# Convolution and HGRN mixer block followed by a routed 32-expert feed-forward layer

A Trainium2 kernel in Tile, and a series of changes to it. Each change is traced through the code, then its result is given.

The kernel first computes modulation vectors and normalised input, then runs a 31-tap convolution branch and an HGRN branch whose projections use weights split into high and low F32R parts. It merges both into the residual `x2`, routes each of 256 tokens to four of 32 experts, and loops over the experts in pairs: `hot_tokens` builds one-hot tiles, `gather` collects up to 64 tokens per expert, two layers run on TensorE, and `scatter` accumulates into the four PSUM banks of `acc`. Conditional blocks treat experts with more than 64 tokens, and `reload()` runs the remaining rounds. Weights stream through the 21 slots of `big`, short-lived tiles come from tag `t` of `med`, PSUM tiles from eight banks of `psp`, and all semaphores follow from the tile accesses.

## The inputs

The reference program's inputs, by name, type and shape:

~~~text
x: float32 [1, 256, 1024]
c: float32 [1, 1024]
w_ada: float32 [1, 1024, 6144]
b_ada: float32 [1, 6144]
g_mix: float32 [1, 1024]
w_in: float32 [1, 1024, 8192]
conv_dw: float32 [1, 31, 1024]
conv_dw_bias: float32 [1, 1024]
conv_ln_g: float32 [1, 1024]
conv_ln_b: float32 [1, 1024]
w_conv_out: float32 [1, 1024, 1024]
lb_param: float32 [2, 1024]
hgrn_norm_g: float32 [1, 128]
w_hgrn_out: float32 [1, 1024, 1024]
w_out: float32 [1, 1024, 1024]
g_ffn: float32 [1, 1024]
w_router: float32 [1, 1024, 32]
b_router: float32 [1, 32]
w1: float32 [1, 32, 1024, 2048]
b1: float32 [1, 32, 2048]
w2: float32 [1, 32, 1024, 1024]
b2: float32 [1, 32, 1024]
g_final: float32 [1024]
~~~

## The kernel

This version passes the check below. Parts that the changes do not touch are left out, as marked.

~~~python
from contextlib import ExitStack, contextmanager
import numpy as np
import concourse.bass as bass
import concourse.tile as tile
from concourse import mybir
from concourse._compat import with_exitstack
F32 = mybir.dt.float32
F32R = mybir.dt.float32r
BF16 = mybir.dt.bfloat16
I32 = mybir.dt.int32
AF = mybir.ActivationFunctionType
ALU = mybir.AluOpType
PSUM = bass.MemoryType.PSUM
P = 128
T = 256
NT = T // P
D = 1024
KT = D // P
E = 32
FF = 1024
CAP = 64
CONV_K = 31
HEADS = 8
TOP_K = 4
ALPHA = 1.702
LIMIT = 7.0
EPS = 1e-6
NSLOT = 21
N_FIRST = 3
RELOAD_AFTER = 13
X2_AT = 16
SECTIONS = (1, 2, 3, 0)
MOD_AT = [6 + (3 * i) // 2 for i in range(16)]
MOD_EXTRA = {}
KEEP_MOD = 4
KEEP_IN = [3] * 32
for _n, _k in ((8, 1), (10, 2), (11, 1), (15, 1), (16, 1), (20, 1), (24, 2), (25, 2), (26, 1), (28, 2), (29, 1)):
    KEEP_IN[_n] += _k
TAPS = [13] * 12 + [6] * 10 + [12] * 10
LN_FROM = 25
KEEP_OUT = 4
E_RUN = E
PR_GMIX = 0
PR_SH1 = 8
PR_SC1 = 16
PR_DWB = 24
PR_LNG = 32
PR_LNB = 40
PR_LB = 48
PR_NG = 64
PR_C = 65
PR_GFFN = 73
PR_DW = 81
PR_COLS = PR_DW + KT * CONV_K
CO_ID = 0
CO_TRI = 128
CO_IOTA = 256
CO_MASK = 384
N_MASK = 6
CO_SEL4 = CO_MASK + N_MASK * 32
CO_SELB = CO_SEL4 + 1
CO_LIM = CO_SELB + 3
CO_COLS = CO_LIM + E
N_EARLY = 3
IN_ORDER = (
    [b for i in range(4) for b in (i, 4 + i)]
    + [8, 9, 12, 13, 10, 11, 14, 15]
    + [16, 17, 18, 19]
    + [20, 21, 22, 23]
    + [24, 25, 26, 27, 28, 29, 30, 31]
)
@with_exitstack
def block_kernel(ctx, tc, xT_d, x_d, prm_d, con_d, wada0_d, wada_d, bada_d, gfin_d, win_d, wco_d, who_d, wo_d,
                 wr_d, br_d, w1_d, b12_d, w2_d, out_d):
    nc = tc.nc
    fix = ctx.enter_context(tc.tile_pool(name="fix", bufs=1))
    big = ctx.enter_context(tc.tile_pool(name="big", bufs=NSLOT))
    med = ctx.enter_context(tc.tile_pool(name="med", bufs=10))
    sml = ctx.enter_context(tc.tile_pool(name="sml", bufs=1))
    psp = ctx.enter_context(tc.tile_pool(name="psp", bufs=8, space=PSUM))
    live = [0]
    def slot(shape, name, dt=F32):
        live[0] += 1
        assert live[0] <= NSLOT, name
        return big.tile(shape, dt, tag="s", name=name)
    def free(n=1):
        live[0] -= n
    reused = {}
    def temp(name, dt=F32):
        return reused[name] if reused else med.tile([P, 512], dt, tag="t", name=name)
    def bank(name):
        return reused[name] if reused else psp.tile([P, 512], F32, tag="ps", name=name)
    pending = []
    loaded = {}
    def queue(key, shape, src, into=None):
        pending.append((key, shape, src, into))
    def load():
        key, shape, src, into = pending.pop(0)
        t = into if into is not None else slot(shape, "w_" + "_".join(map(str, key)))
        nc.sync.dma_start(out=t, in_=src)
        loaded[key] = t
    def pump(keep):
        while pending and live[0] < NSLOT - keep:
            load()
    def fetch(key):
        while key not in loaded:
            load()
        return loaded.pop(key)
    def queue_blocks(nm, src, blocks):
        for b in blocks:
            queue((nm, b), [P, KT, 256], src[b])
    br = fix.tile([32, E], F32, name="br")
    wr = med.tile([P, KT, E], F32, tag="owt", bufs=3, name="wr")
    b12 = fix.tile([96, 3, FF], BF16, name="b12")
    hots = fix.tile([96, E], BF16, name="hots")
    bada = temp("bada")[:32, :]
    def ada_chunks():
        for j in SECTIONS:
            for k2 in range(4):
                yield ("ada", j, k2), [P, 2, D], wada_d[k2 * 2 * P:(k2 + 1) * 2 * P, j * D:(j + 1) * D].rearrange(
                    "(k p) n -> p k n", p=P)
    chunks = ada_chunks()
# ... lines 123 to 131 left out
    queue_blocks("ho", who_d, range(4))
    queue(("b12",), [96, FF], b12_d)
    queue(("wr",), None, wr_d, wr)
    queue(("br",), None, br_d, br)
    queue_blocks("co", wco_d, range(4))
    queue(("x",), [P, NT, D], x_d.rearrange("(t p) d -> p t d", p=P))
# ... lines 138 to 143 left out
    queue(("gfin",), [P, D], gfin_d.partition_broadcast(P))
    xT = slot([P, KT, T], "xT")
    nc.sync.dma_start(out=xT, in_=xT_d.rearrange("(k p) t -> p k t", p=P))
    prm = fix.tile([P, PR_COLS], F32, name="prm")
    nc.scalar.dma_start(out=prm, in_=prm_d)
    con = fix.tile([P, CO_COLS], F32, name="con")
    nc.scalar.dma_start(out=con, in_=con_d)
    pump(9)
    ident = con[:, CO_ID:CO_ID + P]
    tri = con[:, CO_TRI:CO_TRI + P]
    iota = con[:, CO_IOTA:CO_IOTA + P]
    masks = con[:, CO_MASK:CO_SEL4].bitcast(I32).rearrange("p (m j) -> p m j", m=N_MASK)
    sel4 = con[:, CO_SEL4:CO_SEL4 + 1]
    selb = [con[:, CO_SELB + b:CO_SELB + b + 1] for b in range(2)]
    ones = fix.tile([P, P], F32, name="ones")
    nc.vector.memset(ones, 1.0)
    eps = fix.tile([P, 1], F32, name="eps")
    nc.vector.memset(eps, EPS)
    def rsqrt_mean(dst, src, n):
        nc.scalar.activation(dst, src, AF.Sqrt, bias=eps[:dst.shape[0]], scale=1.0 / n)
        nc.vector.reciprocal(out=dst, in_=dst)
    csig = sml.tile([P, KT], F32, name="csig")
    nc.scalar.activation(csig, prm[:, PR_C:PR_C + KT], AF.Sigmoid)
    nc.vector.tensor_tensor(out=csig, in0=csig, in1=prm[:, PR_C:PR_C + KT], op=ALU.mult)
    cact = med.tile([P, KT, 32], F32, tag="owt", bufs=3, name="cact")
    nc.vector.tensor_copy(cact, csig.unsqueeze(2).to_broadcast([P, KT, 32]))
    lbp = prm[:, PR_LB:PR_LB + 16].rearrange("p (l k) -> p l k", l=2)
    lbx = sml.tile([P, KT], F32, name="lbx")
    lbe = sml.tile([P, 2, KT], F32, name="lbe")
    lbv = fix.tile([P, 2, KT], F32, name="lbv")
    nc.vector.tensor_tensor(out=lbx, in0=lbp[:, 0, :], in1=lbp[:, 1, :], op=ALU.max)
    nc.vector.tensor_tensor(out=lbe, in0=lbp, in1=lbx.unsqueeze(1).to_broadcast([P, 2, KT]), op=ALU.subtract)
    nc.scalar.activation(lbe, lbe, AF.Exp)
    nc.vector.tensor_tensor(out=lbx, in0=lbe[:, 0, :], in1=lbe[:, 1, :], op=ALU.add)
    nc.vector.reciprocal(out=lbx, in_=lbx)
    nc.vector.tensor_tensor(out=lbv, in0=lbe, in1=lbx.unsqueeze(1).to_broadcast([P, 2, KT]), op=ALU.mult)
    def column_parts(src, name):
        part = bank(name + "p")
        for i in range(2):
            for g in range(4):
                nc.tensor.matmul(part[g * 32:(g + 1) * 32, :T], lhsT=ones[:, 0:32], rhs=src[:, 2 * g + i, :],
                                 start=i == 0, stop=i == 1)
        sb = temp(name + "s")
        nc.scalar.copy(out=sb[:, :T], in_=part[:, :T])
        return sb
    def column_total(sb, name):
        full = bank(name)
        nc.tensor.matmul(full[:, :T], lhsT=sel4.to_broadcast([P, P]), rhs=sb[:, :T], start=True, stop=True)
        return full[:, :T]
    xsq = slot([P, KT, T], "xsq")
# ... lines 194 to 199 left out
    sc1b = fix.tile([P, KT], F32, name="sc1b")
    nc.vector.tensor_scalar(out=sc1b, in0=prm[:, PR_SC1:PR_SC1 + KT], scalar1=1.0, scalar2=None, op0=ALU.add)
    sh1 = fix.tile([P, KT], F32, name="sh1")
    s1 = fix.tile([P, KT], F32, name="s1")
    hh = slot([P, KT, T], "hh", F32R)
    hl = slot([P, KT, T], "hl", F32R)
    def mod_first(kt):
        w = fetch(("ada0", kt))
        m = bank("mod0")
        for i in range(2):
            for g in range(4):
                nc.tensor.matmul(m[g * 32:(g + 1) * 32, :256], lhsT=cact[:, 2 * g + i, :], rhs=w[:, 2 * g + i, :],
                                 start=i == 0, stop=i == 1)
        free()
        sb = temp("mod0s")
        nc.scalar.copy(out=sb[:, :256], in_=m[:, :256])
        return sb
    def h_tile(kt, sb):
        mt = bank("mt")
        for i in range(2):
            nc.tensor.matmul(mt[:, i:i + 1], lhsT=sb[:, i * P:(i + 1) * P], rhs=sel4, start=True, stop=True)
        col = slice(kt, kt + 1)
        nc.vector.tensor_tensor(out=sh1[:, col], in0=mt[:, 0:1], in1=prm[:, PR_SH1 + kt:PR_SH1 + kt + 1], op=ALU.add)
        nc.vector.scalar_tensor_tensor(out=s1[:, col], in0=mt[:, 1:2], scalar=sc1b[:, col],
                                       in1=prm[:, PR_GMIX + kt:PR_GMIX + kt + 1], op0=ALU.add, op1=ALU.mult)
        nc.vector.tensor_scalar(out=xT[:, kt, :], in0=xT[:, kt, :], scalar1=s1[:, col], scalar2=sh1[:, col],
                                op0=ALU.mult, op1=ALU.add)
        nc.scalar.copy(out=hh[:, kt, :], in_=xT[:, kt, :])
        nc.vector.tensor_tensor(out=hl[:, kt, :], in0=xT[:, kt, :], in1=hh[:, kt, :].bitcast(F32), op=ALU.subtract)
    sh2 = fix.tile([P, KT], F32, name="sh2")
    g2 = fix.tile([P, KT], F32, name="g2")
    ga2 = fix.tile([P, 512], F32, name="ga2")
    ga1 = None
    def mod_section(j):
        nonlocal ga1
        m = bank(f"mod{j}")
        for k2 in range(4):
            w = fetch(("ada", j, k2))
            if k2 == 0:
                for b in range(2):
                    nc.tensor.matmul(m[b * 32:(b + 1) * 32, :],
                                     lhsT=ident[:32, 4 + 2 * j + b:5 + 2 * j + b].to_broadcast([32, 32]),
                                     rhs=bada, start=True, stop=False)
            for h in range(2):
                for b in range(2):
                    g = 2 * h + b
                    nc.tensor.matmul(m[g * 32:(g + 1) * 32, :], lhsT=cact[:, 2 * k2 + h, :],
                                     rhs=w[:, h, b * 512:(b + 1) * 512], start=h == 1 and k2 == 0, stop=k2 == 3)
            free()
            yield
        sb = temp(f"mods{j}")
        nc.scalar.copy(out=sb, in_=m)
        yield
        if j in (1, 2):
            mt = bank("mt")
            for kt in range(KT):
                nc.tensor.matmul(mt[:, kt:kt + 1], lhsT=sb[:, (kt % 4) * P:(kt % 4 + 1) * P], rhs=selb[kt // 4],
                                 start=True, stop=True)
            if j == 1:
                nc.vector.tensor_copy(sh2, mt[:, :KT])
            else:
                nc.vector.scalar_tensor_tensor(out=g2, in0=mt[:, :KT], scalar=1.0, in1=prm[:, PR_GFFN:PR_GFFN + KT],
                                               op0=ALU.add, op1=ALU.mult)
        elif j == 0:
            ga1 = slot([P, D], "ga1")
            for b in range(2):
                bb = bank("bb")
                nc.tensor.matmul(bb, lhsT=selb[b].to_broadcast([P, P]), rhs=sb, start=True, stop=True)
                nc.scalar.copy(out=ga1[:, b * 512:(b + 1) * 512], in_=bb)
        else:
            bb = bank("bb")
            for b in range(2):
                nc.tensor.matmul(bb[b * 64:(b + 1) * 64, :], lhsT=selb[b].to_broadcast([P, 64]), rhs=sb,
                                 start=True, stop=True)
            nc.scalar.copy(out=ga2, in_=bb)
        yield
    parts = {}
    def split_weight(key, eng):
        if key in parts:
            return
        w = fetch(key)
        wh = slot([P, KT, 256], "wh", F32R)
        wl = slot([P, KT, 256], "wl", F32R)
        for i in range(0, KT, 4):
            ks = slice(i, i + 4)
            nc.scalar.copy(out=wh[:, ks, :], in_=w[:, ks, :])
            (eng or nc.vector).tensor_tensor(out=wl[:, ks, :], in0=w[:, ks, :], in1=wh[:, ks, :].bitcast(F32), op=ALU.subtract)
        free()
        parts[key] = wh, wl
    units = [("in", b) for b in IN_ORDER] + [(nm, b) for nm in ("ho", "co", "wo") for b in range(4)]
    def split_unit(n):
        if n < len(units):
            split_weight(units[n], nc.vector if n < N_EARLY + 2 else nc.gpsimd)
    def split(src, name):
        h = slot([P, KT, T], name + "h", F32R)
        l = slot([P, KT, T], name + "l", F32R)
        for kt in range(KT):
            nc.scalar.copy(out=h[:, kt, :], in_=src[:, kt, :])
            nc.vector.tensor_tensor(out=l[:, kt, :], in0=src[:, kt, :], in1=h[:, kt, :].bitcast(F32), op=ALU.subtract)
        return h, l
    def prod_kt(out, kt, wh, wl, ah, al, cols, toks, tokens_out):
        pairs = ((wh, ah), (wh, al), (wl, ah)) if not tokens_out else ((wh, ah), (wl, ah), (wh, al))
        for i, (w, a) in enumerate(pairs):
            lt, rh = w[:, kt, cols], a[:, kt, toks]
            if tokens_out:
                lt, rh = rh, lt
            nc.tensor.matmul(out, lhsT=lt, rhs=rh, start=kt == 0 and i == 0, stop=kt == KT - 1 and i == 2)
    def block_product(key, ah, al, name, tokens_out=False):
        wh, wl = parts.pop(key)
        ps = bank(name).rearrange("p (m t) -> p m t", m=2)
        for m in range(2):
            ms, full = slice(m * P, (m + 1) * P), slice(0, 256)
            for kt in range(KT):
                prod_kt(ps[:, m, :], kt, wh, wl, ah, al, full if tokens_out else ms, ms if tokens_out else full, tokens_out)
        free(2)
        return ps
    def flat(ap):
        return ap.rearrange("p a b -> p (a b)")
    def step(jobs, n):
        while n > 0 and jobs:
            try:
                next(jobs[0])
                n -= 1
            except StopIteration:
                jobs.pop(0)
    u = [None] * 4
    cv = slot([P, KT, T], "cv")
    def conv_taps(i):
        for m in range(2):
            ct = 2 * i + m
            for s in range(CONV_K):
                tap = prm[:, PR_DW + ct * CONV_K + CONV_K - 1 - s:PR_DW + ct * CONV_K + CONV_K - s]
                if s == 0:
                    nc.vector.tensor_scalar(out=cv[:, ct, :], in0=u[i][:, m, :], scalar1=tap,
                                            scalar2=prm[:, PR_DWB + ct:PR_DWB + ct + 1], op0=ALU.mult, op1=ALU.add)
                else:
                    nc.vector.scalar_tensor_tensor(out=cv[:, ct, s:], in0=u[i][:, m, :T - s], scalar=tap,
                                                   in1=cv[:, ct, s:], op0=ALU.mult, op1=ALU.add)
                yield
    q = k = f = None
    at = [None, None]
    def hgrn_half(hb):
# ... lines 342 to 348 left out
        def level32(i):
            ps = bank("lv")[:, 0:256].rearrange("p (n t) -> p n t", t=32)
            for h in range(4):
                for j in range(2):
                    for g in range(4):
                        c = j * P + g * 32
                        nc.tensor.matmul(ps[g * 32:(g + 1) * 32, h * 2 + j, :], lhsT=kv[:, h, c:c + 32],
                                         rhs=qv[:, h, c:c + 32], start=True, stop=True)
            nc.vector.copy_predicated(a32f, masks[:, i, :].unsqueeze(1).to_broadcast([P, 8, 32]), ps)
        def merge(B, cur, nxt):
            n = T // (2 * B)
            q4 = qv.rearrange("p h (n w b) -> p h n w b", w=2, b=B)
# ... lines 361 to 418 left out
    def layer_norm():
        nonlocal yh, yl
        sb = column_parts(cv, "mu")
        yield
        mu = column_total(sb, "mu")
        mus = temp("mus")
        nc.scalar.mul(mus[:, :T], mu, 1.0 / D)
        yield
        nc.vector.tensor_tensor(out=cv, in0=cv, in1=mus[:, :T].unsqueeze(1).to_broadcast([P, KT, T]), op=ALU.subtract)
        csq = slot([P, KT, T], "csq")
        nc.scalar.activation(csq, cv, AF.Square)
        yield
        sb = column_parts(csq, "var")
# ... lines 432 to 434 left out
        rsqrt_mean(rv[:, :T], var, D)
        nc.vector.tensor_tensor(out=cv, in0=cv, in1=rv[:, :T].unsqueeze(1).to_broadcast([P, KT, T]), op=ALU.mult)
        yield
        for ct in range(KT):
            lg, lb_ = prm[:, PR_LNG + ct:PR_LNG + ct + 1], prm[:, PR_LNB + ct:PR_LNB + ct + 1]
            nc.scalar.activation(csq[:, ct, :], cv[:, ct, :], AF.Sigmoid, bias=lb_, scale=lg)
            nc.vector.tensor_scalar(out=cv[:, ct, :], in0=cv[:, ct, :], scalar1=lg, scalar2=lb_, op0=ALU.mult, op1=ALU.add)
            nc.vector.tensor_tensor(out=cv[:, ct, :], in0=cv[:, ct, :], in1=csq[:, ct, :], op=ALU.mult)
        free(1)
        yield
        yh, yl = split(cv, "y")
        free(1)
        yield
    def hgrn_out():
        nonlocal oh, ol
        og = slot([P, HEADS, T], "og")
        oss = bank("oss")
        def square_sums(hp, osq):
            nc.tensor.matmul(oss[hp * 32:(hp + 1) * 32, :], lhsT=ones[:, 0:32], rhs=osq, start=True, stop=True)
        before = None
        for hp in range(HEADS // 2):
            if before is not None:
                square_sums(*before)
            ob = bank("ob").rearrange("p (m t) -> p m t", m=2)
            for m in range(2):
                h = 2 * hp + m
                a = at[h // 4][:, 0:4 * 3 * P].rearrange("p (h j t) -> p h j t", h=4, j=3)
                nc.tensor.matmul(ob[:, m, :], lhsT=v[:, 0, h * P:(h + 1) * P], rhs=a[:, h % 4, 0:2, :],
                                 start=True, stop=False)
                nc.tensor.matmul(ob[:, m, P:T], lhsT=v[:, 1, h * P:(h + 1) * P], rhs=a[:, h % 4, 2, :],
                                 start=False, stop=True)
            osq = temp("osq")
            nc.scalar.activation(osq, flat(ob), AF.Square)
            nc.vector.scalar_tensor_tensor(out=og[:, 2 * hp:2 * hp + 2, :], in0=ob, scalar=prm[:, PR_NG:PR_NG + 1],
                                           in1=sg[:, 2 * hp:2 * hp + 2, :], op0=ALU.mult, op1=ALU.mult)
            before = hp, osq
            yield
        square_sums(*before)
        free(4)
        orr = temp("orr")
# ... lines 475 to 478 left out
        for hp in range(HEADS // 2):
            ob = bank("ors")
            nc.tensor.matmul(ob, lhsT=ident[:, 32 * hp:32 * hp + 1].to_broadcast([P, P]), rhs=orr, start=True, stop=True)
            ov, hs = og[:, 2 * hp:2 * hp + 2, :], slice(2 * hp, 2 * hp + 2)
            nc.vector.tensor_tensor(out=flat(ov), in0=flat(ov), in1=ob, op=ALU.mult)
            nc.scalar.copy(out=oh[:, hs, :], in_=ov)
            nc.vector.tensor_tensor(out=ol[:, hs, :], in0=ov, in1=oh[:, hs, :].bitcast(F32), op=ALU.subtract)
            if hp % 2:
                yield
        free(1)
    v = sg = gc = gh = yh = yl = oh = ol = None
    a_ps = None
    early = {}
    for st in range(KT + 2):
        if st < KT:
            ms = mod_first(st)
        if st == 1:
            for b in IN_ORDER[:N_EARLY]:
                split_unit(IN_ORDER.index(b))
# ... lines 498 to 502 left out
                wh, wl = parts[("in", b)]
                for m in range(2):
                    prod_kt(early[b][m], st - 2, wh, wl, hh, hl, slice(m * P, (m + 1) * P), slice(0, T), False)
        if st < KT:
            h_tile(st, ms)
        pump(KEEP_MOD)
    for b in IN_ORDER[:N_EARLY]:
        parts.pop(("in", b))
    free(2 * N_EARLY)
    free()
    taps, lv0, lv1, norms, lns = [], [], [], [], []
    mods = [mod_section(j) for j in SECTIONS]
    for n, b in enumerate(IN_ORDER):
        part, i = divmod(b, 4)
        cs = slice(2 * i, 2 * i + 2)
        pump(KEEP_IN[n])
        if n + 1 >= N_EARLY:
            split_unit(n + 1)
        if n >= N_EARLY:
# ... lines 522 to 594 left out
    step(mods, 100)
    mg = slot([P, KT, T], "mg")
    for b in range(4):
        cs = slice(2 * b, 2 * b + 2)
        pump(KEEP_OUT)
        split_unit(32 + b + 1)
        ps = block_product(("ho", b), oh, ol, "ho_ps")
        nc.vector.tensor_tensor(out=mg[:, cs, :], in0=ps, in1=gh[:, cs, :], op=ALU.mult)
        step(lns, 1)
    free(3)
# ... lines 605 to 608 left out
    for b in range(4):
        cs = slice(2 * b, 2 * b + 2)
        pump(KEEP_OUT)
        split_unit(36 + b + 1)
        ps = block_product(("co", b), yh, yl, "co_ps")
        tm = temp("tm").rearrange("p (m t) -> p m t", m=2)
        nc.vector.tensor_tensor(out=tm, in0=ps, in1=gc[:, cs, :], op=ALU.mult)
        nc.vector.tensor_tensor(out=mg[:, cs, :], in0=mg[:, cs, :], in1=tm, op=ALU.add)
        nc.scalar.copy(out=mh[:, cs, :], in_=mg[:, cs, :])
        nc.vector.tensor_tensor(out=ml[:, cs, :], in0=mg[:, cs, :], in1=mh[:, cs, :].bitcast(F32), op=ALU.subtract)
    free(4)
    raw = fetch(("b12",))
    for i in range(3):
        b16 = med.tile([96, FF], BF16, tag="t", name="b16")
        nc.scalar.copy(out=b16, in_=raw)
        for j in range(3):
            nc.scalar.copy(out=b12[i * 32:(i + 1) * 32, j, :], in_=b16[j * 32:(j + 1) * 32, :])
        if i < 2:
            nc.vector.tensor_tensor(out=raw, in0=raw, in1=b16, op=ALU.subtract)
    free()
    for i in range(3):
        nc.vector.tensor_copy(hots[i * 32:(i + 1) * 32, :], ident[i * 32:(i + 1) * 32, i * 32:(i + 1) * 32])
    fetch(("wr",))
    fetch(("br",))
    rb = bank("rb")
    for kt in range(KT):
        nc.tensor.matmul(rb[:, :E], lhsT=sh2[:, kt:kt + 1].to_broadcast([P, P]), rhs=wr[:, kt, :], start=kt == 0, stop=False)
    nc.tensor.matmul(rb[:, :E], lhsT=ident[:32, 0:1].to_broadcast([32, P]), rhs=br, start=False, stop=True)
    rbs = fix.tile([P, E], F32, name="rbs")
    nc.vector.tensor_copy(rbs, rb[:, :E])
    nc.vector.tensor_tensor(out=wr, in0=wr, in1=g2.unsqueeze(2).to_broadcast([P, KT, E]), op=ALU.mult)
    x2 = fetch(("x",))
    x2T = slot([P, KT, T], "x2T")
    part_ss = sml.tile([P, NT, 4], F32, name="part_ss")
    lg = [bank(f"lg{t}")[:, 0:E] for t in range(NT)]
    def route_part(b):
        tp = bank("tp").rearrange("p (k t j) -> p k t j", k=2, t=NT)
        for kk in range(2):
            for t in range(NT):
                kt = 2 * b + kk
                nc.tensor.transpose(tp[:, kk, t, :], x2[:, t, kt * P:(kt + 1) * P], ident)
        nc.scalar.copy(out=x2T[:, 2 * b:2 * b + 2, :], in_=tp.rearrange("p k t j -> p k (t j)"))
    def logits_part(b):
        for t in range(NT):
            for kk in range(2):
                kt = 2 * b + kk
                nc.tensor.matmul(lg[t], lhsT=x2T[:, kt, t * P:(t + 1) * P], rhs=wr[:, kt, :],
                                 start=kt == 0, stop=kt == KT - 1)
    for b in range(4):
        cs = slice(b * 256, (b + 1) * 256)
        pump(KEEP_OUT)
        split_unit(40 + b + 1)
        ps = block_product(("wo", b), mh, ml, "wo_ps", True)
        if b > 0:
            route_part(b - 1)
# ... lines 664 to 666 left out
        nc.vector.tensor_tensor(out=tm, in0=ps, in1=ga1[:, cs].unsqueeze(1).to_broadcast([P, 2, 256]), op=ALU.mult)
        nc.vector.tensor_tensor(out=x2[:, :, cs], in0=x2[:, :, cs], in1=tm, op=ALU.add)
        tq = temp("tq").rearrange("p (m t) -> p m t", m=2)
        for t in range(NT):
            nc.scalar.activation(tq[:, t, :], x2[:, t, cs], AF.Square, accum_out=part_ss[:, t, b:b + 1])
    free(3)
    logits_part(2)
    route_part(3)
    logits_part(3)
    r2 = sml.tile([P, NT], F32, name="r2")
    nc.vector.tensor_reduce(out=r2, in_=part_ss, axis=mybir.AxisListType.X, op=ALU.add)
    rsqrt_mean(r2, r2, D)
    free(1)
    pump(4)
    def small(name, shape=(P, NT, E), dt=F32):
        return sml.tile(list(shape), dt, tag=name, name=name)
    def wide(ap, n=E):
        return ap.unsqueeze(2).to_broadcast([P, NT, n])
    lo = small("lo")
    top = small("top", (P, NT, 8))
    nmx = small("nmx", (P, NT))
    ex = small("ex")
    for t in range(NT):
        nc.vector.scalar_tensor_tensor(out=lo[:, t, :], in0=lg[t], scalar=r2[:, t:t + 1], in1=rbs,
                                       op0=ALU.mult, op1=ALU.add)
# ... lines 692 to 696 left out
    thr = top[:, :, TOP_K - 1]
    gt = small("gt")
    ge = small("ge")
    eqa = small("eqa", (P, NT, 16 + E))
    eqb = small("eqb", (P, NT, 16 + E))
    nc.gpsimd.memset(eqa, 0.0)
    nc.gpsimd.memset(eqb, 0.0)
    need = small("need", (P, NT))
    eq = small("eq")
    sel = small("sel")
    nc.vector.tensor_tensor(out=eqa[:, :, 16:], in0=lo, in1=wide(thr), op=ALU.is_equal)
# ... lines 708 to 719 left out
    pc = bank("pc")[:, 0:3 * E].rearrange("p (t e) -> p t e", t=3)
    nc.tensor.matmul(pc[:, 0, :], lhsT=tri, rhs=sel[:, 0, :], start=True, stop=True)
    nc.tensor.matmul(pc[:, 1, :], lhsT=ones, rhs=sel[:, 0, :], start=True, stop=False)
    nc.tensor.matmul(pc[:, 1, :], lhsT=tri, rhs=sel[:, 1, :], start=False, stop=True)
    nc.tensor.matmul(pc[:, 2, :], lhsT=ones, rhs=sel[:, 0, :], start=True, stop=False)
    nc.tensor.matmul(pc[:, 2, :], lhsT=ones, rhs=sel[:, 1, :], start=False, stop=True)
    pos = small("pos")
    nc.vector.scalar_tensor_tensor(out=pos, in0=pc[:, 0:2, :], scalar=1.0, in1=sel, op0=ALU.add, op1=ALU.mult)
    wt = small("wt")
    wsum = small("wsum", (P, NT))
    nc.vector.tensor_tensor(out=wt, in0=ex, in1=sel, op=ALU.mult)
    nc.vector.tensor_reduce(out=wsum, in_=wt, axis=mybir.AxisListType.X, op=ALU.add)
    nc.vector.reciprocal(out=wsum, in_=wsum)
    nc.vector.tensor_tensor(out=wt, in0=wt, in1=wide(wsum), op=ALU.mult)
    cnt = small("cnt", (P, E), I32)
    nc.vector.tensor_copy(cnt, pc[:, 2, :])
    lim = con[:, CO_LIM:CO_LIM + E]
    rest = small("rest", (P, E))
    nc.vector.tensor_tensor(out=rest, in0=pc[:, 2, :], in1=lim, op=ALU.subtract)
    most = small("most", (P, 1))
    mosti = small("mosti", (P, 1), I32)
    nc.vector.tensor_reduce(out=most, in_=rest, axis=mybir.AxisListType.X, op=ALU.max)
    nc.vector.tensor_copy(mosti, most)
    acc = [[bank(f"acc{t}{g}") for g in range(2)] for t in range(NT)]
    @contextmanager
    def within():
        o, x, a, b = (temp("arm") for _ in range(4))
        p, u, v_ = (bank("arm_ps") for _ in range(3))
        reused.update(o=o, xg=x, gl=a, li=b, si=o, xg_ps=p, wt_ps=p, u_gl=u, u_lin=v_, ta=u, yp=p, ys0=a, ys1=b)
        yield
        reused.clear()
    def hot_tokens(places, weights):
        n = len(places)
        o = temp("o")[:, :2 * NT * n * CAP].rearrange("p (o t s) -> p o t s", o=2, t=NT)
        for i in range(n):
            js = slice(i * CAP, (i + 1) * CAP)
            for t in range(NT):
                nc.vector.tensor_scalar(out=o[:, 0, t, js], in0=iota[:, 0:CAP], scalar1=places[i][t],
                                        scalar2=r2[:, t:t + 1], op0=ALU.is_equal, op1=ALU.mult)
                nc.vector.tensor_scalar(out=o[:, 1, t, js], in0=iota[:, 0:CAP], scalar1=places[i][t],
                                        scalar2=weights[i][t], op0=ALU.is_equal, op1=ALU.mult)
        return o
    def gather(o, owt):
        n = o.shape[3] // CAP
        xg = [None] * KT
        for h in range(n):
            ks = range(h * KT // n, (h + 1) * KT // n)
            ps = bank("xg_ps").rearrange("p (k s) -> p k s", s=n * CAP)
            sb = temp("xg").rearrange("p (k s) -> p k s", s=n * CAP)
            for i, kt in enumerate(ks):
                for t in range(NT):
                    nc.tensor.matmul(ps[:, i, :], lhsT=x2[:, t, kt * P:(kt + 1) * P], rhs=o[:, 0, t, :],
                                     start=t == 0, stop=t == NT - 1)
            for i, kt in enumerate(ks):
                nc.vector.tensor_scalar(out=sb[:, i, :], in0=ps[:, i, :], scalar1=g2[:, kt:kt + 1],
                                        scalar2=sh2[:, kt:kt + 1], op0=ALU.mult, op1=ALU.add)
                xg[kt] = sb[:, i, :]
        wt_ps = bank("wt_ps")[:n * CAP, 0:T]
        for t in range(NT):
            nc.tensor.transpose(wt_ps[:, t * P:(t + 1) * P], o[:, 1, t, :], ident)
        nc.scalar.copy(out=owt[:n * CAP, :], in_=wt_ps)
        return xg
    def first_layer(xg, i, w1s, hot):
        up = [bank("u_gl"), bank("u_lin")]
        for nb in range(2):
            for g in range(2):
                nc.tensor.matmul(up[nb][g * 64:(g + 1) * 64, :], lhsT=hot, rhs=b12[:, nb, g * 512:(g + 1) * 512],
                                 start=True, stop=False)
        for kt in range(KT):
            w = w1s(kt)
            for nb in range(2):
                for g in range(2):
                    c = nb * FF + g * 512
                    nc.tensor.matmul(up[nb][g * 64:(g + 1) * 64, :], lhsT=xg[kt][:, i * CAP:(i + 1) * CAP],
                                     rhs=w[:, c:c + 512], start=False, stop=kt == KT - 1)
        gl = temp("gl")
        li = temp("li")
        si = temp("si")
        nc.vector.tensor_scalar(out=gl, in0=up[0], scalar1=LIMIT, scalar2=None, op0=ALU.min)
        nc.scalar.activation(si, gl, AF.Sigmoid, scale=ALPHA)
        nc.vector.tensor_scalar(out=li, in0=up[1], scalar1=LIMIT, scalar2=-LIMIT, op0=ALU.min, op1=ALU.max)
        nc.vector.scalar_tensor_tensor(out=li, in0=li, scalar=1.0, in1=gl, op0=ALU.add, op1=ALU.mult)
        nc.vector.tensor_tensor(out=li, in0=li, in1=si, op=ALU.mult)
        return li
    def turn(li, at_):
        ta = bank("ta")
        for j in range(4):
            nc.tensor.transpose(ta[:, j * P:(j + 1) * P], li[:, j * P:(j + 1) * P], ident)
        nc.scalar.copy(out=at_, in_=ta)
    def second_layer(at_, w2s, hot):
        aT = at_.rearrange("p (j g s) -> p j g s", j=4, g=2)
        yp = bank("yp")
        for g in range(2):
            nc.tensor.matmul(yp[g * 64:(g + 1) * 64, :], lhsT=hot, rhs=b12[:, 2, g * 512:(g + 1) * 512],
                             start=True, stop=False)
        for k2 in range(4):
            w = w2s(k2)
            for kk in range(2):
                kt = k2 * 2 + kk
                for g in range(2):
                    nc.tensor.matmul(yp[g * 64:(g + 1) * 64, :], lhsT=aT[:, kt % 4, kt // 4, :],
                                     rhs=w[:, kk, g * 512:(g + 1) * 512], start=False, stop=kt == KT - 1)
        return yp
    def scale(yp, ys, i):
        for g in range(2):
            gs = slice(g * 64, (g + 1) * 64)
            nc.vector.tensor_tensor(out=ys[g][i * CAP:(i + 1) * CAP, :], in0=yp[gs, :], in1=ga2[gs, :], op=ALU.mult)
    def scatter(owt, ys, n, first=False, last=False):
        for t in range(NT):
            for g in range(2):
                nc.tensor.matmul(acc[t][g], lhsT=owt[:n * CAP, t * P:(t + 1) * P], rhs=ys[g][:n * CAP, :],
                                 start=first, stop=last)
    def back():
        return med.tile([P, T], F32, tag="owt", bufs=3, name="owt")
    def columns(src, e):
        return [src[:, t, e:e + 1] for t in range(NT)]
    def hot_of(e):
        return hots[:, e:e + 1].to_broadcast([96, CAP])
    def hot_pair(p):
        es = range(2 * p, 2 * p + 2)
        return hot_tokens([columns(pos, e) for e in es], [columns(wt, e) for e in es])
    def gather_pair(o):
        owt = back()
        return gather(o, owt), owt
    def shifted(src, by, nm):
        to = med.tile([P, NT], F32, tag="shifted", bufs=2, name=nm)
        nc.vector.tensor_scalar(out=to, in0=src, scalar1=-float(by), scalar2=None, op0=ALU.add)
        return [to[:, t:t + 1] for t in range(NT)]
    def reload():
        thot = small("thot", (P, E))
        tsel = sml.tile([P, NT, E], F32, tag="gt", name="tsel")
        tpos = small("tpos", (P, NT))
        twt = small("twt", (P, NT))
        tcnt = small("tcnt", (P, 1))
        tcnti = small("tcnti", (P, 1), I32)
        ctr = small("ctr", (P, 1))
        thots = med.tile([96, CAP], BF16, tag="thots", bufs=1, name="thots")
        tat = temp("tat")
        def pick(dst, src):
            nc.vector.tensor_tensor(out=tsel, in0=src, in1=thot.unsqueeze(1).to_broadcast([P, NT, E]), op=ALU.mult)
            nc.vector.tensor_reduce(out=dst, in_=tsel, axis=mybir.AxisListType.X, op=ALU.add)
        for b in range(3):
            with tc.If(nc.values_load(mosti[0:1, 0:1]) > b * CAP):
                nc.vector.memset(ctr, 1.0)
                with tc.For_i(0, E, 1) as e:
                    nc.vector.tensor_scalar(out=thot, in0=iota[:, 0:E], scalar1=ctr, scalar2=None, op0=ALU.is_equal)
                    nc.vector.tensor_scalar(out=ctr, in0=ctr, scalar1=1.0, scalar2=None, op0=ALU.add)
                    nc.vector.tensor_tensor(out=tsel[:, 0, :], in0=rest, in1=thot, op=ALU.mult)
                    nc.vector.tensor_reduce(out=tcnt, in_=tsel[:, 0, :], axis=mybir.AxisListType.X, op=ALU.add)
                    nc.vector.tensor_copy(tcnti, tcnt)
                    with tc.If(nc.values_load(tcnti[0:1, 0:1]) > b * CAP):
                        pick(tpos, pos)
                        pick(twt, wt)
                        nc.vector.tensor_tensor(out=tsel[:, 0, :], in0=lim, in1=thot, op=ALU.mult)
                        nc.vector.tensor_reduce(out=tcnt, in_=tsel[:, 0, :], axis=mybir.AxisListType.X, op=ALU.add)
                        nc.vector.tensor_scalar(out=tpos, in0=tpos, scalar1=tcnt, scalar2=-float(b * CAP),
                                                op0=ALU.subtract, op1=ALU.add)
                        nc.vector.tensor_tensor(out=tsel[:96, 0, :], in0=ident[:96, 0:E], in1=thot[:96, :], op=ALU.mult)
                        for i in range(1, 3):
                            qs = slice(i * 32, (i + 1) * 32)
                            nc.vector.tensor_tensor(out=tsel[qs, 0, :], in0=ident[qs, qs], in1=thot[qs, :], op=ALU.mult)
                        nc.vector.tensor_reduce(out=tcnt[:96], in_=tsel[:96, 0, :], axis=mybir.AxisListType.X, op=ALU.add)
                        nc.vector.tensor_copy(thots, tcnt[:96].to_broadcast([96, CAP]))
                        owt = back()
                        ring = [slot([P, 2 * FF], f"r{i}") for i in range(3)]
                        turns = [0]
                        def again():
                            w = ring[turns[0] % 3]
                            turns[0] += 1
                            return w
                        def w1s(kt):
                            w = again()
                            nc.sync.dma_start(out=w, in_=w1_d[bass.ds(e, 1), kt * P:(kt + 1) * P, :].rearrange(
                                "o p f -> p (o f)"))
                            return w
                        def w2s(k2):
                            w = again().rearrange("p (k d) -> p k d", k=2)
                            nc.sync.dma_start(out=w, in_=w2_d[bass.ds(e, 1), k2 * 2 * P:(k2 + 1) * 2 * P, :].rearrange(
                                "o (k p) d -> p (o k) d", p=P))
                            return w
                        with within():
                            xg = gather(hot_tokens([[tpos[:, t:t + 1] for t in range(NT)]],
                                                   [[twt[:, t:t + 1] for t in range(NT)]]), owt)
                            turn(first_layer(xg, 0, w1s, thots), tat)
                            ys = [temp(f"ys{g}") for g in range(2)]
                            scale(second_layer(tat, w2s, thots), ys, 0)
                            scatter(owt, ys, 1)
                        free(3)
    def take(key):
        w = fetch(key)
        free()
        return w
    def keep(held, key):
        held.append(fetch(key))
        return held[-1]
    keep_free = 3
    nxt = gather_pair(hot_pair(0))
    for e in range(E_RUN):
        i = e % 2
        if i == 0:
            xg, owt = nxt
        hot = hot_of(e)
        pump(keep_free)
        w1h, w2h = [], []
        if i == 1 and e + 1 < E_RUN:
            o = hot_pair(e // 2 + 1)
        li = first_layer(xg, i, lambda kt: keep(w1h, ("w1", e, kt)) if e >= N_FIRST else take(("w1", e, kt)), hot)
        if e >= N_FIRST:
            at2 = temp("at2")
            owt2 = back()
            more = nc.values_load(cnt[0:1, e:e + 1])
            with tc.If(more > CAP):
                with within():
                    xg2 = gather(hot_tokens([shifted(pos[:, :, e], CAP, "pos2")], [columns(wt, e)]), owt2)
                    turn(first_layer(xg2, 0, lambda kt: w1h[kt], hot), at2)
            free(KT)
        if i == 0 and e > 0:
            scatter(*before, 2, e == 2)
        if i == 1 and e + 1 < E_RUN:
            nxt = gather_pair(o)
        at_ = temp("actT")
        turn(li, at_)
        pump(keep_free)
        if e == X2_AT:
            for t in range(NT):
                for g in range(2):
                    nc.tensor.matmul(acc[t][g], lhsT=ident, rhs=x2[:, t, g * 512:(g + 1) * 512], start=False, stop=False)
        yp = second_layer(at_, lambda k2: keep(w2h, ("w2", e, k2)) if e >= N_FIRST else take(("w2", e, k2)), hot)
        if i == 0:
            ys = [temp(f"ys{g}") for g in range(2)]
        scale(yp, ys, i)
        before = owt, ys
        if e >= N_FIRST:
            with tc.If(more > CAP):
                ys2 = [temp(f"ys{g}") for g in range(2)]
                scale(second_layer(at2, lambda k2: w2h[k2], hot), ys2, 0)
                scatter(owt2, ys2, 1)
            free(4)
        if e == RELOAD_AFTER:
            reload()
            keep_free = 0
    scatter(*before, 2, last=True)
    gfin = fetch(("gfin",))
    fin = slot([P, NT, D], "fin")
    fss = small("fss", (P, NT, 2))
    fr = small("fr", (P, NT))
    for t in range(NT):
        for g in range(2):
            sq = temp("fsq")
            nc.scalar.activation(sq, acc[t][g], AF.Square, accum_out=fss[:, t, g:g + 1])
        nc.vector.tensor_reduce(out=fr[:, t:t + 1], in_=fss[:, t, :], axis=mybir.AxisListType.X, op=ALU.add)
        rsqrt_mean(fr[:, t:t + 1], fr[:, t:t + 1], D)
        for g in range(2):
            nc.vector.scalar_tensor_tensor(out=fin[:, t, g * 512:(g + 1) * 512], in0=acc[t][g], scalar=fr[:, t:t + 1],
                                           in1=gfin[:, g * 512:(g + 1) * 512], op0=ALU.mult, op1=ALU.mult)
        nc.sync.dma_start(out=out_d[t * P:(t + 1) * P, :], in_=fin[:, t, :])
def _constants():
    con = np.zeros((P, CO_COLS), np.float32)
    con[:, CO_ID:CO_ID + P] = np.eye(P)
    con[:, CO_TRI:CO_TRI + P] = np.triu(np.ones((P, P)), 1)
    con[:, CO_IOTA:CO_IOTA + P] = np.arange(P) % CAP + 1
    s = np.arange(P)[:, None] % 32
    t = np.arange(32)[None, :]
# ... lines 983 to 995 left out
    def ch(a):
        return np.moveaxis(a.reshape(*a.shape[:-1], KT, P), -1, 0).reshape(P, -1)
# ... lines 998 to 1011 left out
    def blocks(w):
        return w.reshape(KT, P, -1, 256).transpose(2, 1, 0, 3)
# ... lines 1014 to 1019 left out
def kernel(**inputs):
# ... lines 1021 to 1024 left out
    for name, a in layout(inputs).items():
        a = np.ascontiguousarray(a)
        arrays[f"in_{name}_dram"] = a
        args.append(nc.dram_tensor(f"in_{name}_dram", a.shape, mybir.dt.from_np(a.dtype), kind="ExternalInput").ap())
    args.append(nc.dram_tensor("out_0_dram", (T, D), F32, kind="ExternalOutput").ap())
# ... lines 1030 to 1034 left out
~~~

## The check

Each version is built for the chip and then run in the instruction-level simulator with its race detector on. The run must end, and the outputs must be finite and agree with the reference within bounds. A version can fail by a data race (a PSUM bank conflict among them), a semaphore race, a deadlock, NaN or inf, wrong values, a read of memory that it has not written, or a refusal by the build. The simulator fills memory that was never written with NaN and refuses most reads of bytes that still belong to an earlier tile. Tile gives a tile its slot at its first write; tiles of one tag take their slots in the order in which the code first writes them, while other ready work may be reordered; a deadlock over slots is found when the kernel is built.

## Change 1, to the kernel above

~~~diff
--- before.py
+++ after.py
@@ -71,13 +71,17 @@
 )
 @with_exitstack
 def block_kernel(ctx, tc, xT_d, x_d, prm_d, con_d, wada0_d, wada_d, bada_d, gfin_d, win_d, wco_d, who_d, wo_d,
-                 wr_d, br_d, w1_d, b12_d, w2_d, out_d):
+                 wr_d, br_d, w1_d, b12_d, w2_d, out_d, dbg=None):
     nc = tc.nc
+    dbg = dbg or {}
     fix = ctx.enter_context(tc.tile_pool(name="fix", bufs=1))
     big = ctx.enter_context(tc.tile_pool(name="big", bufs=NSLOT))
     med = ctx.enter_context(tc.tile_pool(name="med", bufs=10))
     sml = ctx.enter_context(tc.tile_pool(name="sml", bufs=1))
     psp = ctx.enter_context(tc.tile_pool(name="psp", bufs=8, space=PSUM))
+    def dump(name, ap):
+        if name in dbg:
+            nc.gpsimd.dma_start(out=dbg[name], in_=ap)
     live = [0]
     def slot(shape, name, dt=F32):
         live[0] += 1
@@ -441,6 +445,7 @@
             nc.vector.tensor_scalar(out=cv[:, ct, :], in0=cv[:, ct, :], scalar1=lg, scalar2=lb_, op0=ALU.mult, op1=ALU.add)
             nc.vector.tensor_tensor(out=cv[:, ct, :], in0=cv[:, ct, :], in1=csq[:, ct, :], op=ALU.mult)
         free(1)
+        dump("y", cv)
         yield
         yh, yl = split(cv, "y")
         free(1)
@@ -485,6 +490,7 @@
             nc.vector.tensor_tensor(out=ol[:, hs, :], in0=ov, in1=oh[:, hs, :].bitcast(F32), op=ALU.subtract)
             if hp % 2:
                 yield
+        dump("og", og)
         free(1)
     v = sg = gc = gh = yh = yl = oh = ol = None
     a_ps = None
@@ -673,6 +679,7 @@
     logits_part(2)
     route_part(3)
     logits_part(3)
+    dump("x2", x2)
     r2 = sml.tile([P, NT], F32, name="r2")
     nc.vector.tensor_reduce(out=r2, in_=part_ss, axis=mybir.AxisListType.X, op=ALU.add)
     rsqrt_mean(r2, r2, D)
@@ -740,6 +747,8 @@
     mosti = small("mosti", (P, 1), I32)
     nc.vector.tensor_reduce(out=most, in_=rest, axis=mybir.AxisListType.X, op=ALU.max)
     nc.vector.tensor_copy(mosti, most)
+    dump("wt", wt)
+    dump("pos", pos)
     acc = [[bank(f"acc{t}{g}") for g in range(2)] for t in range(NT)]
     @contextmanager
     def within():
@@ -748,19 +757,17 @@
         reused.update(o=o, xg=x, gl=a, li=b, si=o, xg_ps=p, wt_ps=p, u_gl=u, u_lin=v_, ta=u, yp=p, ys0=a, ys1=b)
         yield
         reused.clear()
-    def hot_tokens(places, weights):
+    def gather(places, weights, owt):
         n = len(places)
         o = temp("o")[:, :2 * NT * n * CAP].rearrange("p (o t s) -> p o t s", o=2, t=NT)
+        oh_, ow = o[:, 0], o[:, 1]
         for i in range(n):
             js = slice(i * CAP, (i + 1) * CAP)
             for t in range(NT):
-                nc.vector.tensor_scalar(out=o[:, 0, t, js], in0=iota[:, 0:CAP], scalar1=places[i][t],
+                nc.vector.tensor_scalar(out=oh_[:, t, js], in0=iota[:, 0:CAP], scalar1=places[i][t],
                                         scalar2=r2[:, t:t + 1], op0=ALU.is_equal, op1=ALU.mult)
-                nc.vector.tensor_scalar(out=o[:, 1, t, js], in0=iota[:, 0:CAP], scalar1=places[i][t],
+                nc.vector.tensor_scalar(out=ow[:, t, js], in0=iota[:, 0:CAP], scalar1=places[i][t],
                                         scalar2=weights[i][t], op0=ALU.is_equal, op1=ALU.mult)
-        return o
-    def gather(o, owt):
-        n = o.shape[3] // CAP
         xg = [None] * KT
         for h in range(n):
             ks = range(h * KT // n, (h + 1) * KT // n)
@@ -835,12 +842,10 @@
         return [src[:, t, e:e + 1] for t in range(NT)]
     def hot_of(e):
         return hots[:, e:e + 1].to_broadcast([96, CAP])
-    def hot_pair(p):
+    def gather_pair(p):
         es = range(2 * p, 2 * p + 2)
-        return hot_tokens([columns(pos, e) for e in es], [columns(wt, e) for e in es])
-    def gather_pair(o):
         owt = back()
-        return gather(o, owt), owt
+        return gather([columns(pos, e) for e in es], [columns(wt, e) for e in es], owt), owt
     def shifted(src, by, nm):
         to = med.tile([P, NT], F32, tag="shifted", bufs=2, name=nm)
         nc.vector.tensor_scalar(out=to, in0=src, scalar1=-float(by), scalar2=None, op0=ALU.add)
@@ -898,8 +903,8 @@
                                 "o (k p) d -> p (o k) d", p=P))
                             return w
                         with within():
-                            xg = gather(hot_tokens([[tpos[:, t:t + 1] for t in range(NT)]],
-                                                   [[twt[:, t:t + 1] for t in range(NT)]]), owt)
+                            xg = gather([[tpos[:, t:t + 1] for t in range(NT)]],
+                                        [[twt[:, t:t + 1] for t in range(NT)]], owt)
                             turn(first_layer(xg, 0, w1s, thots), tat)
                             ys = [temp(f"ys{g}") for g in range(2)]
                             scale(second_layer(tat, w2s, thots), ys, 0)
@@ -913,7 +918,7 @@
         held.append(fetch(key))
         return held[-1]
     keep_free = 3
-    nxt = gather_pair(hot_pair(0))
+    nxt = gather_pair(0)
     for e in range(E_RUN):
         i = e % 2
         if i == 0:
@@ -921,8 +926,6 @@
         hot = hot_of(e)
         pump(keep_free)
         w1h, w2h = [], []
-        if i == 1 and e + 1 < E_RUN:
-            o = hot_pair(e // 2 + 1)
         li = first_layer(xg, i, lambda kt: keep(w1h, ("w1", e, kt)) if e >= N_FIRST else take(("w1", e, kt)), hot)
         if e >= N_FIRST:
             at2 = temp("at2")
@@ -930,13 +933,13 @@
             more = nc.values_load(cnt[0:1, e:e + 1])
             with tc.If(more > CAP):
                 with within():
-                    xg2 = gather(hot_tokens([shifted(pos[:, :, e], CAP, "pos2")], [columns(wt, e)]), owt2)
+                    xg2 = gather([shifted(pos[:, :, e], CAP, "pos2")], [columns(wt, e)], owt2)
                     turn(first_layer(xg2, 0, lambda kt: w1h[kt], hot), at2)
             free(KT)
         if i == 0 and e > 0:
             scatter(*before, 2, e == 2)
         if i == 1 and e + 1 < E_RUN:
-            nxt = gather_pair(o)
+            nxt = gather_pair(e // 2 + 1)
         at_ = temp("actT")
         turn(li, at_)
         pump(keep_free)
~~~

The change adds a `dbg` argument with `dump` hooks, folds `hot_tokens` into `gather`, and builds the next pair's `o` after the first layer and its `tc.If` block. Two things are to be checked: whether the ten slots of tag `t` suffice for the new order of first writes, and whether the `o` regions `gather` reads are those written through `oh_` and `ow`.

From `e = 3` on, the first `with tc.If(more > CAP):` of an iteration takes five slots of tag `t`: four `arm` tiles, and `at2`, whose first write is the `turn` inside. Across it an even iteration keeps two `xg` halves, the two `ys` in `before`, and `li`. Five and five fill the ten slots. An odd iteration keeps only `ys` and `li`, because `xg` ended with `first_layer` and `o` is not yet written: eight. Afterwards `o`, two new `xg` and `actT` join `ys`, `li` and `at2`: eight again. `reload()` needs `tat` and four `arm` beside two `ys` and two `xg`: nine. The second block of an iteration adds two `ys2` to `at2`, two `xg` and two `ys`: seven. Ten suffice.

`oh_, ow = o[:, 0], o[:, 1]` are views of one tile, so the two `tensor_scalar` calls write `o[:, 0, t, js]` and `o[:, 1, t, js]`. Over `i` the ranges `js` cover all `n * CAP` columns, for both `t`. The matmul reads `o[:, 0, t, :]` and the transpose `o[:, 1, t, :]`, so each element read has been written, and the shared tile orders the accesses.

Verdict: it passes the check.

Result: the version passed the check.

## Change 2, on top of change 1

This one passes the check and is taken as given; a later change starts from it.

~~~diff
--- before.py
+++ after.py
@@ -76,7 +76,7 @@
     dbg = dbg or {}
     fix = ctx.enter_context(tc.tile_pool(name="fix", bufs=1))
     big = ctx.enter_context(tc.tile_pool(name="big", bufs=NSLOT))
-    med = ctx.enter_context(tc.tile_pool(name="med", bufs=10))
+    med = ctx.enter_context(tc.tile_pool(name="med", bufs=8))
     sml = ctx.enter_context(tc.tile_pool(name="sml", bufs=1))
     psp = ctx.enter_context(tc.tile_pool(name="psp", bufs=8, space=PSUM))
     def dump(name, ap):
@@ -114,7 +114,7 @@
         for b in blocks:
             queue((nm, b), [P, KT, 256], src[b])
     br = fix.tile([32, E], F32, name="br")
-    wr = med.tile([P, KT, E], F32, tag="owt", bufs=3, name="wr")
+    wr = fix.tile([P, KT, E], F32, name="wr")
     b12 = fix.tile([96, 3, FF], BF16, name="b12")
     hots = fix.tile([96, E], BF16, name="hots")
     bada = temp("bada")[:32, :]
@@ -169,7 +169,7 @@
     csig = sml.tile([P, KT], F32, name="csig")
     nc.scalar.activation(csig, prm[:, PR_C:PR_C + KT], AF.Sigmoid)
     nc.vector.tensor_tensor(out=csig, in0=csig, in1=prm[:, PR_C:PR_C + KT], op=ALU.mult)
-    cact = med.tile([P, KT, 32], F32, tag="owt", bufs=3, name="cact")
+    cact = fix.tile([P, KT, 32], F32, name="cact")
     nc.vector.tensor_copy(cact, csig.unsqueeze(2).to_broadcast([P, KT, 32]))
     lbp = prm[:, PR_LB:PR_LB + 16].rearrange("p (l k) -> p l k", l=2)
     lbx = sml.tile([P, KT], F32, name="lbx")
@@ -686,7 +686,7 @@
     free(1)
     pump(4)
     def small(name, shape=(P, NT, E), dt=F32):
-        return sml.tile(list(shape), dt, tag=name, name=name)
+        return sml.tile(list(shape), dt, name=name)
     def wide(ap, n=E):
         return ap.unsqueeze(2).to_broadcast([P, NT, n])
     lo = small("lo")
@@ -775,7 +775,7 @@
             sb = temp("xg").rearrange("p (k s) -> p k s", s=n * CAP)
             for i, kt in enumerate(ks):
                 for t in range(NT):
-                    nc.tensor.matmul(ps[:, i, :], lhsT=x2[:, t, kt * P:(kt + 1) * P], rhs=o[:, 0, t, :],
+                    nc.tensor.matmul(ps[:, i, :], lhsT=x2[:, t, kt * P:(kt + 1) * P], rhs=oh_[:, t, :],
                                      start=t == 0, stop=t == NT - 1)
             for i, kt in enumerate(ks):
                 nc.vector.tensor_scalar(out=sb[:, i, :], in0=ps[:, i, :], scalar1=g2[:, kt:kt + 1],
@@ -783,7 +783,7 @@
                 xg[kt] = sb[:, i, :]
         wt_ps = bank("wt_ps")[:n * CAP, 0:T]
         for t in range(NT):
-            nc.tensor.transpose(wt_ps[:, t * P:(t + 1) * P], o[:, 1, t, :], ident)
+            nc.tensor.transpose(wt_ps[:, t * P:(t + 1) * P], ow[:, t, :], ident)
         nc.scalar.copy(out=owt[:n * CAP, :], in_=wt_ps)
         return xg
     def first_layer(xg, i, w1s, hot):
@@ -852,7 +852,7 @@
         return [to[:, t:t + 1] for t in range(NT)]
     def reload():
         thot = small("thot", (P, E))
-        tsel = sml.tile([P, NT, E], F32, tag="gt", name="tsel")
+        tsel = small("tsel", (P, NT, E))
         tpos = small("tpos", (P, NT))
         twt = small("twt", (P, NT))
         tcnt = small("tcnt", (P, 1))
@@ -936,14 +936,12 @@
                     xg2 = gather([shifted(pos[:, :, e], CAP, "pos2")], [columns(wt, e)], owt2)
                     turn(first_layer(xg2, 0, lambda kt: w1h[kt], hot), at2)
             free(KT)
-        if i == 0 and e > 0:
-            scatter(*before, 2, e == 2)
         if i == 1 and e + 1 < E_RUN:
             nxt = gather_pair(e // 2 + 1)
         at_ = temp("actT")
         turn(li, at_)
         pump(keep_free)
-        if e == X2_AT:
+        if e == min(X2_AT, E_RUN - 1):
             for t in range(NT):
                 for g in range(2):
                     nc.tensor.matmul(acc[t][g], lhsT=ident, rhs=x2[:, t, g * 512:(g + 1) * 512], start=False, stop=False)
@@ -951,7 +949,8 @@
         if i == 0:
             ys = [temp(f"ys{g}") for g in range(2)]
         scale(yp, ys, i)
-        before = owt, ys
+        if i == 1:
+            scatter(owt, ys, 2, e == 1, e == E_RUN - 1)
         if e >= N_FIRST:
             with tc.If(more > CAP):
                 ys2 = [temp(f"ys{g}") for g in range(2)]
@@ -961,7 +960,6 @@
         if e == RELOAD_AFTER:
             reload()
             keep_free = 0
-    scatter(*before, 2, last=True)
     gfin = fetch(("gfin",))
     fin = slot([P, NT, D], "fin")
     fss = small("fss", (P, NT, 2))
~~~

## Change 3, to the kernel above

~~~diff
--- before.py
+++ after.py
@@ -71,13 +71,17 @@
 )
 @with_exitstack
 def block_kernel(ctx, tc, xT_d, x_d, prm_d, con_d, wada0_d, wada_d, bada_d, gfin_d, win_d, wco_d, who_d, wo_d,
-                 wr_d, br_d, w1_d, b12_d, w2_d, out_d):
+                 wr_d, br_d, w1_d, b12_d, w2_d, out_d, dbg=None):
     nc = tc.nc
+    dbg = dbg or {}
     fix = ctx.enter_context(tc.tile_pool(name="fix", bufs=1))
     big = ctx.enter_context(tc.tile_pool(name="big", bufs=NSLOT))
-    med = ctx.enter_context(tc.tile_pool(name="med", bufs=10))
+    med = ctx.enter_context(tc.tile_pool(name="med", bufs=8))
     sml = ctx.enter_context(tc.tile_pool(name="sml", bufs=1))
     psp = ctx.enter_context(tc.tile_pool(name="psp", bufs=8, space=PSUM))
+    def dump(name, ap):
+        if name in dbg:
+            nc.gpsimd.dma_start(out=dbg[name], in_=ap)
     live = [0]
     def slot(shape, name, dt=F32):
         live[0] += 1
@@ -110,7 +114,7 @@
         for b in blocks:
             queue((nm, b), [P, KT, 256], src[b])
     br = fix.tile([32, E], F32, name="br")
-    wr = med.tile([P, KT, E], F32, tag="owt", bufs=3, name="wr")
+    wr = fix.tile([P, KT, E], F32, name="wr")
     b12 = fix.tile([96, 3, FF], BF16, name="b12")
     hots = fix.tile([96, E], BF16, name="hots")
     bada = temp("bada")[:32, :]
~~~

The change adds a `dbg` argument and an uncalled `dump` helper, cuts `med` from ten buffers to eight, and moves `wr` from tag `owt` to `fix`. Two things are to be checked: whether eight slots of tag `t` hold `xg`, the `ys` kept in `before`, `li`, `at2` and the four `arm` tiles at their peak, and whether `wr` fits in `fix` for the whole kernel.

The first conditional block comes at `e = 3`. Its body needs five slots of tag `t`: four tiles from `temp("arm")`, and `at2`, first written by the `turn` inside. `xg` ended with `first_layer`, but four tiles stay live across the block: `li`, the two `ys` made at `e = 2`, and `o`, which `o = hot_pair(e // 2 + 1)` wrote ahead of the first layer. Four and five make nine; `bufs=8` leaves four free.

No holder can let go. `o` waits for `gather_pair(o)`, `li` for `turn(li, at_)`, and `ys` for `scale` and the scatter at `e = 4`. All of these stand behind the block, and their banks `xg_ps`, `ta` and `yp` come after its three `arm_ps` tiles in tag `ps`. The block waits for a fifth slot, and the readers that would free one wait for the block. Its eight `w1h` tiles stay held too, so later weight loads into `big` stall.

`wr` takes 1 KiB in `fix` while `med` gives back 4 KiB, so space is not at fault: the schedule cannot be completed.

Verdict: it deadlocks.

Result: the version deadlocked.

~~~text
DeadlockException: Deadlock detected!
Tile arm_4651 (needed by I-4650, BassTileConditionalBlock from kernel.py::935) is waiting for a slot of tag 't' of pool 'med' (bufs=8); only 4 of that tag's slots are held (by li_4634, o_4586, ys0_4574, ys1_4575), but this control-flow block can't start until as many are free as its body uses.
Tile w_w2_4_0_4783 (needed by I-4784, InstDMACopy from kernel.py::104) is waiting for a slot of tag 's' of pool 'big' (bufs=21); all of that tag's slots are held by w_w1_3_0_4451, w_w1_3_1_4474, w_w1_3_2_4476, w_w1_3_3_4478, w_w1_3_4_4480, w_w1_3_5_4539, w_w1_3_6_4541, w_w1_3_7_4543, w_w1_4_0_4553, w_w1_4_1_4578, w_w1_4_2_4580, w_w1_4_3_4582, w_w1_4_4_4584, w_w1_4_5_4777, w_w1_4_6_4779, w_w1_4_7_4781, w_w2_3_0_4545, w_w2_3_1_4547, w_w2_3_2_4549, w_w2_3_3_4551, w_x_3423.
[cut]
~~~

## Change 4, on top of change 2

~~~diff
--- before.py
+++ after.py
@@ -515,6 +515,7 @@
     for b in IN_ORDER[:N_EARLY]:
         parts.pop(("in", b))
     free(2 * N_EARLY)
+    dump("h", xT)
     free()
     taps, lv0, lv1, norms, lns = [], [], [], [], []
     mods = [mod_section(j) for j in SECTIONS]
@@ -622,6 +623,7 @@
         nc.vector.tensor_tensor(out=mg[:, cs, :], in0=mg[:, cs, :], in1=tm, op=ALU.add)
         nc.scalar.copy(out=mh[:, cs, :], in_=mg[:, cs, :])
         nc.vector.tensor_tensor(out=ml[:, cs, :], in0=mg[:, cs, :], in1=mh[:, cs, :].bitcast(F32), op=ALU.subtract)
+    dump("mg", mg)
     free(4)
     raw = fetch(("b12",))
     for i in range(3):
@@ -941,7 +943,7 @@
         at_ = temp("actT")
         turn(li, at_)
         pump(keep_free)
-        if e == min(X2_AT, E_RUN - 1):
+        if e == X2_AT:
             for t in range(NT):
                 for g in range(2):
                     nc.tensor.matmul(acc[t][g], lhsT=ident, rhs=x2[:, t, g * 512:(g + 1) * 512], start=False, stop=False)
@@ -949,8 +951,7 @@
         if i == 0:
             ys = [temp(f"ys{g}") for g in range(2)]
         scale(yp, ys, i)
-        if i == 1:
-            scatter(owt, ys, 2, e == 1, e == E_RUN - 1)
+        before = owt, ys
         if e >= N_FIRST:
             with tc.If(more > CAP):
                 ys2 = [temp(f"ys{g}") for g in range(2)]
@@ -960,6 +961,7 @@
         if e == RELOAD_AFTER:
             reload()
             keep_free = 0
+    scatter(*before, 2, last=True)
     gfin = fetch(("gfin",))
     fin = slot([P, NT, D], "fin")
     fss = small("fss", (P, NT, 2))
~~~

The change adds `dump` calls for `xT` and `mg`, tests `X2_AT` directly, and replaces the in-loop pair scatter with recording `before` and one scatter after the loop. Two things are to be checked: whether every pair's `owt` and `ys` are scattered into `acc` exactly once, and whether the first matmul into each `acc` bank carries `start=True`.

`before = owt, ys` is rebound in each of the 32 iterations, and its only reader is `scatter(*before, 2, last=True)` behind the loop. Only pair 15 gets there; the main contributions of pairs 0 to 14 never reach `acc`. That is a wrong-value fault, visible only after the output is written.

The matmuls into `acc[0][0]` are now `scatter(owt2, ys2, 1)` in the conditional blocks from `e = 3`, the scatter in `reload()`, the identity matmul at `e == X2_AT`, and the final scatter. `first` defaults to False and the identity passes `start=False`, so none starts the bank. The tile gets its slot at its first write, in code order inside the block of `e = 3`. Tag `ps` has eight banks, which tiles such as `u_gl` have already used, filling 128 partitions by 512 columns.

By the Trainium skill's PSUM page, a matmul without the first flag adds where the written bit is set. The first accumulation therefore reads words left by such a tile, and the simulator refuses it inside the loop, before the lost pairs can show. A chip would add the leftovers.

Verdict: it reads memory that it has not written, or goes out of bounds.

Result: the version read memory that it had not written, or went out of bounds.

~~~text
RuntimeError: Attempt to read data for psum tensor acc00_4194 (id: 118) accessed memory that's potentially conflicting with
  - u_gl_4482 (line 96, id: 136)
~~~
